# A change to a kernel

A Trainium2 kernel in raw Bass. Each change is traced through the code before it is run; then its result is given, and at the end why.

## The inputs

From the reference program:

~~~python
D_MODEL = 1024
BATCH = 1
SEQ = 256
DEPTH = 2
CHUNK = 64
N_MIXERS = 4
Q_BLOCK = 128
EPS = 1e-6
GMLP_CHUNK = 128
GMLP_WIDTH = 1024
GMLP_GROUPS = 8
GMLP_GROUP_DIM = GMLP_WIDTH // GMLP_GROUPS
DIFF_HEADS = 8
DIFF_HEAD_DIM = 64
DIFF_V_DIM = 2 * DIFF_HEAD_DIM
FOX_HEADS = 16
FOX_HEAD_DIM = 64
RNN_WIDTH = 1280
RNN_BLOCKS = 16
RNN_BLOCK_DIM = RNN_WIDTH // RNN_BLOCKS
RNN_CONV = 4
RGLRU_C = 8.0
D_FF = 2816
FFN_CONV = 3
REL_BUCKETS = 32
REL_MAX_DIST = 128
N_A = (DEPTH - 0 + N_MIXERS - 1) // N_MIXERS
N_B = (DEPTH - 1 + N_MIXERS - 1) // N_MIXERS
N_C = (DEPTH - 2 + N_MIXERS - 1) // N_MIXERS
N_D = (DEPTH - 3 + N_MIXERS - 1) // N_MIXERS
N_A_2 = DEPTH // 2
N_B_2 = DEPTH - N_A_2
POOL_WINDOWS = (2, 4, 8, 16)
POOL_GROUPS = len(POOL_WINDOWS)
GC = D_MODEL // POOL_GROUPS
N_HEADS = 16
HEAD_DIM = D_MODEL // N_HEADS
D_FF_2 = 4 * D_MODEL
_drawn_inputs = setup_inputs
def setup_inputs(seed=0):
    out = dict(first_inputs(seed))
    for name, value in second_inputs(seed + 1).items():
        if name != "x":
            out[name + "_2"] = value
    return out
def setup_inputs(seed=0):
    import zlib
    import numpy as np
    out = dict(_drawn_inputs(seed))
    spreads = {}
    factors = {'ffn_conv_b': 4.173, 'kv_norm_g_2': 2.983}
    for name, (base, spread) in spreads.items():
        noise = np.random.default_rng([zlib.crc32(name.encode()), seed]).standard_normal(out[name].shape)
        drawn = base * np.exp(spread * noise) if base else spread * noise
        out[name] = __import__('jax').numpy.asarray(drawn.astype(out[name].dtype))
    for name, factor in factors.items():
        out[name] = (out[name] * factor).astype(out[name].dtype)
    return out
~~~

## The kernel

This version passes the check below. Parts that the changes do not touch are left out, as marked.

~~~python
import math
from contextlib import ExitStack
import numpy as np
import concourse.bass as bass
from concourse import mybir
F32 = mybir.dt.float32
F32R = mybir.dt.float32r
ALU = mybir.AluOpType
ACT = mybir.ActivationFunctionType
AX = mybir.AxisListType
P = 128
T = 256
D = 1024
DT = D // P
NB = 4
EPS = 1e-6
FF = 2816
FT = FF // P
FI = FT // 2
F2 = 4096
MI = F2 // P // 2
UNIT = 16 * P
RAW = 3
CUT = 3
LAG = 2
TURN = 6
HD = 64
QK_SCALE = HD ** -0.5
LAMBDA_INIT = 0.8 - 0.6 * math.exp(-0.3)
WINDOWS = (2, 4, 8, 16)
PAD = 16
NEG = -1e30
BUCKETS = 32
REL = 384
KEYS = 3 * P
U_GMLP = 0
U_FFN0 = U_GMLP + 12
U_DIFF = U_FFN0 + 3 * FI
U_FFN1 = U_DIFF + 16
U_POOL = U_FFN1 + 3 * FI
U_MLP0 = U_POOL + 1
U_STICK = U_MLP0 + 2 * MI
U_MLP1 = U_STICK + 16
UNITS = U_MLP1 + 2 * MI
J_START, J_GMLP, J_FFN0, J_DIFF, J_FFN1, J_POOL, J_MLP0, J_STICK, J_MLP1 = range(-1, 8)
COLS = {}
_at = 0
for _name, _n in (("norm_g", 8 * DT), ("mix_pre", 2 * DT), ("mix_post", 2 * DT), ("mlp_pre", 2 * DT),
                  ("mlp_post", 2 * DT), ("kv_norm", DT), ("pool_scale", DT), ("sub_g", 1),
                  ("conv_b", 2 * 2 * FT), ("conv_w", 2 * 3 * 2 * FT), ("pool_edge", 4 * PAD)):
    COLS[_name] = _at
    _at += _n
NCOL = _at
STICK_AT = {2: 0, 3: 1, 4: 2, 5: 3, 7: 4, 8: 5, 10: 6, 11: 7}
LN_DONE = 11
ROW_LN_G, ROW_LN_B, ROW_BS, ROW_LAM = 0, D, 2 * D, 3 * D
NROW = 3 * D + 4 * HD
def norm_col(layer, n):
    return COLS["norm_g"] + (4 * layer + n) * DT
def build(nc, xT, cols, rows, ws, wsT, rel_bias, onehot, line_dram, lines_dram, out):
    ctx = ExitStack()
    with ctx:
        def sb(name, shape, dt=F32):
            return ctx.enter_context(nc.sbuf_tensor(name, shape, dt))
        def sem(name):
            return ctx.enter_context(nc.semaphore(name))
        raw = sb("raw", [P, RAW, UNIT])
        w_hi = sb("w_hi", [P, CUT, UNIT], F32R)
        w_lo = sb("w_lo", [P, CUT, UNIT], F32R)
# ... lines 70 to 88 left out
        bias = sb("bias", [P, 8, KEYS])
# ... lines 90 to 93 left out
        eps = sb("eps", [P, 1])
        table = sb("table", [P, 1])
# ... lines 96 to 103 left out
        def view(at, *shape):
            n = math.prod(shape)
            assert at + n <= 42 * 256
            v = region[:, at:at + n]
            if len(shape) == 2:
                return v.rearrange("p (a b) -> p a b", a=shape[0])
            if len(shape) == 3:
                return v.rearrange("p (a b c) -> p a b c", a=shape[0], b=shape[1])
            return v
        uT = view(0, DT, T)
        gv = view(2048, 2, D)
        row = view(4096, NROW)
        wst = view(4096 + NROW, 8, P)
        stats = view(4096 + NROW + 1024, 4, 6)
        mv = view(4096 + NROW + 1048, 2, 2)
        ln_sd = view(4096 + NROW + 1052, 2)
# ... lines 120 to 136 left out
        HW = T + 2
# ... lines 138 to 143 left out
        pz = view(4096, 2, D)
        band = view(6400, len(WINDOWS), KEYS)
        assert (5248 + 4 * T) <= 6400
        acc = ctx.enter_context(nc.psum_tensor("acc", [P, NB, 2 * T], F32))
        wk = ctx.enter_context(nc.psum_tensor("wk", [P, NB, 2 * T], F32))
        raw_landed = [sem(f"raw_landed{s}") for s in range(RAW)]
        hi_ready, lo_ready, unit_done = sem("hi_ready"), sem("lo_ready"), sem("unit_done")
        x_landed = [sem(f"x_landed{b}") for b in range(NB)]
        prm_landed = sem("prm_landed")
        row_landed = sem("row_landed")
        rel_landed = sem("rel_landed")
        consts_set = sem("consts_set")
        eps_set = sem("eps_set")
# ... lines 157 to 166 left out
        v_gelu, u_scaled, u_gelu = sem("v_gelu"), sem("u_scaled"), sem("u_gelu")
        ln_step, ln_sd_ready, spatial_done = sem("ln_step"), sem("ln_sd_ready"), sem("spatial_done")
        gate_step, gate_hi, gate_lo = sem("gate_step"), sem("gate_hi"), sem("gate_lo")
        wst_masked = sem("wst_masked")
# ... lines 171 to 196 left out
        def plus(c, k, it):
            return c if it is None else it * k + c
        def landed(eng, u, it=None):
            eng.wait_ge(raw_landed[u % RAW], plus(16 * (u // RAW + 1), 16 * (TURN // RAW), it))
        def split_hi(act, u, it=None):
            if u >= UNITS:
                return
            landed(act, u, it)
            if u >= CUT:
                act.wait_ge(unit_done, plus(u - CUT + 1, TURN, it))
            act.activation(w_hi[:, u % CUT, :], raw[:, u % RAW, :], ACT.Copy).then_inc(hi_ready, 1)
        def split_lo(dve, u, it=None):
            if u >= UNITS:
                return
            dve.wait_ge(hi_ready, plus(u + 1, TURN, it))
            dve.tensor_tensor(w_lo[:, u % CUT, :], raw[:, u % RAW, :], w_hi[:, u % CUT, :].bitcast(F32),
                              ALU.subtract).then_inc(lo_ready, 1)
        def ffn_units(base, i):
            a = base + (3 * i - 2 if i >= LAG else 2 * i)
            return a, a + 1, base + (3 * i + 6 if i < FI - LAG else 2 * FI + i)
        def mlp_units(base, i):
            return base + (2 * i - 2 if i >= LAG else i), base + (2 * i + 3 if i < MI - LAG else MI + i)
        GAINS = {
            J_START: (None, [norm_col(0, 0)]),
# ... lines 221 to 223 left out
            J_FFN1: (norm_col(1, 3), [COLS["mix_pre"]]),
            J_POOL: (None, [COLS["mlp_pre"]]),
            J_MLP0: (COLS["mlp_post"], [COLS["mix_pre"] + DT, COLS["kv_norm"]]),
            J_STICK: (COLS["mix_post"] + DT, [COLS["mlp_pre"] + DT]),
            J_MLP1: (COLS["mlp_post"] + DT, []),
        }
        LAST = {J_GMLP: U_FFN0 - 1, J_FFN0: U_DIFF - 1, J_DIFF: U_FFN1 - 1, J_FFN1: U_POOL - 1,
                J_POOL: U_POOL, J_MLP0: U_STICK - 1, J_STICK: U_MLP1 - 1, J_MLP1: UNITS - 1}
        def early_splits(n):
            last = LAST[n]
            return (last + CUT, last + CUT + 1) if n in (J_GMLP, J_DIFF, J_POOL, J_STICK) else (last + CUT,)
        ahi_before = {n: 8 * sum(bool(GAINS[m][1]) for m in range(J_START, n)) for n in GAINS}
        def post_gain(n, j):
            return pool_g[:, j:j + 1] if n == J_POOL else prm[:, GAINS[n][0] + j:GAINS[n][0] + j + 1]
# ... lines 238 to 241 left out
        def x_tile_ready(eng, n, j):
            if j < 2:
                eng.wait_ge(x_first, 2 * n + j + 1)
            else:
                eng.wait_ge(x_rest, (DT - 2) * n + j - 1)
        def group_mapped(eng, g):
            if g == NB - 1:
                eng.wait_ge(unit_done, U_POOL + 1)
            else:
                eng.wait_ge(pool_mapped, g + 1)
        def result(n):
            return wk if n in (J_GMLP, J_DIFF, J_STICK) else acc
        def stick_out(t):
            return wk[:, 3, 0:T] if t < DT - 2 else acc[:, t - (DT - 2), 0:T]
        def two(ap):
            return ap.rearrange("p (e t) -> p e t", e=2)
        block = ctx.enter_context(nc.Block())
        @block.sync
        def _(sp_):
            sp_.dma_start(prm[:, :], cols).then_inc(prm_landed, 16)
            for b in range(NB):
                sp_.dma_start(x[:, 2 * b:2 * b + 2, :], xT[:, 2 * b:2 * b + 2, :]).then_inc(x_landed[b], 16)
            for u in range(RAW):
                sp_.dma_start(raw[:, u, :], ws[u]).then_inc(raw_landed[u], 16)
            sp_.dma_start(relb[:, :], rel_bias).then_inc(rel_landed, 16)
            sp_.dma_start(hot[:, :], onehot).then_inc(rel_landed, 16)
            sp_.dma_start(row, rows.broadcast_to([P, NROW])).then_inc(row_landed, 16)
            sp_.dma_start(wst, wsT).then_inc(row_landed, 16)
            turns, rest = divmod(UNITS - RAW, TURN)
            with sp_.Fori(0, turns) as it:
                for c in range(TURN):
                    u = RAW + c
                    sp_.wait_ge(lo_ready, it * TURN + (u - RAW + 1))
                    sp_.dma_start(raw[:, u % RAW, :], ws[it * TURN + u]).then_inc(raw_landed[u % RAW], 16)
            for u in range(UNITS - rest, UNITS):
                sp_.wait_ge(lo_ready, u - RAW + 1)
                sp_.dma_start(raw[:, u % RAW, :], ws[u]).then_inc(raw_landed[u % RAW], 16)
            for b in range(NB):
                x_tile_ready(sp_, J_MLP1, 2 * b + 1)
                sp_.dma_start(out[:, 2 * b:2 * b + 2, :], x[:, 2 * b:2 * b + 2, :]).then_inc(out_stored, 16)
            sp_.wait_ge(out_stored, 16 * NB)
        @block.gpsimd
        def _(pool):
# ... lines 285 to 310 left out
            def junction(n):
                for j in range(2, DT):
                    pool.wait_ge(term_ready, DT * n + j + 1)
                    pool.tensor_tensor(x[:, j, :], x[:, j, :], sq_t[:, j, :], ALU.add).then_inc(x_rest, 1)
# ... lines 315 to 347 left out
            for g in range(len(WINDOWS)):
                for at in (0, T):
                    b = band[:, g, at:at + P]
                    pool.tensor_tensor(b, b, ident[:, :], ALU.subtract).then_inc(band_ready, 1)
            for n in (J_FFN1, J_POOL, J_MLP0, J_STICK, J_MLP1):
                junction(n)
        @block.tensor
        def _(pe):
            def three(o, w, wl, h, l, first, last):
                pe.matmul(o, w, h, start=first, stop=False, skip_group_check=True)
                pe.matmul(o, w, l, start=False, stop=False, skip_group_check=True)
                return pe.matmul(o, wl, h, start=False, stop=last, skip_group_check=True)
            def unit_feat(u, bank, hi=a_hi, lo=a_lo, it=None, x_at=None, x_sem=alo_ready):
                pe.wait_ge(lo_ready, plus(u + 1, TURN, it))
                wh = w_hi[:, u % CUT, :].rearrange("p (k m) -> p k m", k=DT)
                wl = w_lo[:, u % CUT, :].rearrange("p (k m) -> p k m", k=DT)
                for k in range(DT):
                    if x_at is not None:
                        pe.wait_ge(x_sem, x_at + k + 1)
                    for m in range(2):
                        c = slice(m * P, (m + 1) * P)
                        mm = three(wk[:, bank, m * T:(m + 1) * T], wh[:, k, c], wl[:, k, c],
                                   hi[:, k, :], lo[:, k, :], k == 0 and m == 0, k == DT - 1)
                mm.then_inc(unit_done, 1)
            def unit_token(u, bank, x_at=None, hi=a_hi, lo=a_lo, res=wk):
                pe.wait_ge(lo_ready, u + 1)
                wh = w_hi[:, u % CUT, :].rearrange("p (k m) -> p k m", k=DT)
                wl = w_lo[:, u % CUT, :].rearrange("p (k m) -> p k m", k=DT)
                for k in range(DT):
                    if x_at is not None:
                        pe.wait_ge(alo_ready, x_at + k + 1)
                    for n in range(2):
                        c = slice(n * P, (n + 1) * P)
                        mm = three(res[:, bank, n * T:(n + 1) * T], hi[:, k, c], lo[:, k, c],
                                   wh[:, k, :], wl[:, k, :], k == 0 and n == 0, k == DT - 1)
                mm.then_inc(unit_done, 1)
            def unit_down(u, k_hi, k_lo, first, it=None, res=acc):
                pe.wait_ge(lo_ready, plus(u + 1, TURN, it))
                wh = w_hi[:, u % CUT, :].rearrange("p (k m) -> p k m", k=2)
                wl = w_lo[:, u % CUT, :].rearrange("p (k m) -> p k m", k=2)
                for m in range(DT):
                    for kk in range(2):
                        c = slice(m * P, (m + 1) * P)
                        mm = three(res[:, m // 2, (m % 2) * T:(m % 2 + 1) * T], wh[:, kk, c], wl[:, kk, c],
                                   k_hi(kk), k_lo(kk), first and kk == 0 and m % 2 == 0, False)
                mm.then_inc(unit_done, 1)
            def bank_mean(n, b, mean):
                pe.wait_ge(acc_squared, NB * n + b + 1)
                for e in range(2):
                    mm = pe.matmul(mean, mean1[:, :], sq[:, b, e * T:(e + 1) * T],
                                   start=b == 0 and e == 0, stop=b == NB - 1 and e == 1, skip_group_check=True)
                if b == NB - 1:
                    mm.then_inc(mean_done, 1)
            def last_down(n, u, k_hi, k_lo, res=acc, mean=wk[:, 3, 0:T]):
# ... lines 402 to 404 left out
                for b in range(NB):
                    for m in (2 * b, 2 * b + 1):
                        c = slice(m * P, (m + 1) * P)
                        for kk in range(2):
                            mm = three(res[:, b, (m % 2) * T:(m % 2 + 1) * T], wh[:, kk, c], wl[:, kk, c],
                                       k_hi(kk), k_lo(kk), False, kk == 1)
                    mm.then_inc(unit_done if b == NB - 1 else bank_done, 1)
                    if b:
                        bank_mean(n, b - 1, mean)
                bank_mean(n, NB - 1, mean)
            def x_mean(n):
                pe.wait_ge(x_summed, n + 2)
                for e in range(2 if n != J_FFN1 else 0):
                    pe.matmul(wk[:, 3, 0:T], mean1[:, :], sq[:, 0, e * T:(e + 1) * T],
                              start=e == 0, stop=e == 1, skip_group_check=True)
                for tt in range(2):
                    for e in range(2):
                        mm = pe.matmul(wk[:, 3, T + tt:T + tt + 1], sq[:, 0, e * T + tt * P:e * T + (tt + 1) * P],
                                       mean1[:, 0:1], start=n == J_FFN1 and tt == 0 and e == 0, stop=e == 1,
                                       skip_group_check=True)
                mm.then_inc(mean2_done, 1)
            pe.wait_ge(consts_set, 9)
            def line_by_position():
                pe.wait_ge(rel_landed, 32)
                pe.matmul(wk[0:8, 2, 0:REL], relb[:, :], hot[:, :], start=True, stop=True).then_inc(line_made, 1)
            for q in range(4):
                unit_token(U_GMLP + q, q, x_at=0 if q == 0 else None, res=acc)
                if q == 0:
                    line_by_position()
                if q == 1:
                    x_mean(J_START)
            for q in range(4):
                if q == 2:
                    pe.wait_ge(line_copied, 1)
                if q == 3:
                    pe.wait_ge(sd2_ready, 1)
                unit_feat(U_GMLP + 4 + q, q)
            pe.wait_ge(ln_step, LN_DONE)
            pe.wait_ge(wst_masked, 1)
            for g in range(8):
                for n in range(2):
                    c = (g % 2) * T + n * P
                    mm = pe.matmul(acc[:, g // 2, c:c + P], gv[:, n, g * P:(g + 1) * P], wst[:, g, :],
                                   start=True, stop=True, skip_group_check=True)
                if g % 2:
                    mm.then_inc(spatial_done, 1)
            def b_pair(q):
                return lambda kk: b_hi[:, 2 * q + kk, :], lambda kk: b_lo[:, 2 * q + kk, :]
            for q in range(3):
                pe.wait_ge(gate_lo, q + 1)
                unit_down(U_GMLP + 8 + q, *b_pair(q), q == 0, res=wk)
            pe.wait_ge(gate_lo, 4)
            last_down(J_GMLP, U_GMLP + 11, *b_pair(3), res=wk, mean=acc[:, 0, 0:T])
            def ffn_up(l, base, i, it=None, x_at=None, mean_of=None):
                s = ffn[l]
                ua, ub, _ = ffn_units(base, i)
                if i >= 2:
                    pe.wait_ge(s["padded"], plus(2 * (i - 2) + 2, 4, it))
                unit_feat(ua, 2 * (i % 2), it=it, x_at=x_at)
                if mean_of is not None:
                    pe.wait_ge(sd2_ready, mean_of + 2)
                unit_feat(ub, 2 * (i % 2) + 1, it=it)
            def ffn_down(l, base, i, it=None):
                s = ffn[l]
                pe.wait_ge(s["hid_lo"], plus(i + 1, 2, it))
                unit_down(ffn_units(base, i)[2], *b_pair(i % 2), i == 0, it=it)
# ... lines 471 to 484 left out
            def diff_scores(h):
                e = h % 2
                if h >= 2:
                    pe.wait_ge(o_lo, h - 1)
                for m in range(2):
                    r = slice(HD * m, HD * m + HD)
                    pe.matmul(acc[:, 2 * e + m, 0:2 * P], qT[r, h, P:2 * P], kT[r, h, 0:2 * P],
                              start=True, stop=True, skip_group_check=True)
                    mm = pe.matmul(acc[:, 2 * e + m, 2 * P:3 * P], qT[r, h, 0:P], kT[r, h, 0:P],
                                   start=True, stop=True, skip_group_check=True)
                mm.then_inc(scores_done, 1)
            def diff_turn(h):
                e = h % 2
                pe.wait_ge(attn_ready, 2 * (h + 1))
                for b, c in enumerate((2, 0, 1)):
                    mm = pe.transpose(acc[:, 2 * e, b * P:(b + 1) * P], pr[:, e, c * P:(c + 1) * P], ident[:, :])
                mm.then_inc(attn_turned, 1)
            def diff_av(h):
                e = h % 2
                pe.wait_ge(attnT_ready, h + 1)
                v = slice(h * P, (h + 1) * P)
                pe.matmul(acc[:, 2 * e + 1, 0:P], prT[:, e, 0:P], av[:, 0, v],
                          start=True, stop=True, skip_group_check=True)
                pe.matmul(acc[:, 2 * e + 1, P:T], prT[:, e, P:2 * P], av[:, 0, v],
                          start=True, stop=False, skip_group_check=True)
                pe.matmul(acc[:, 2 * e + 1, P:T], prT[:, e, 2 * P:3 * P], av[:, 1, v],
                          start=False, stop=True, skip_group_check=True).then_inc(av_done, 1)
            def diff_back(j):
                for h in (2 * j, 2 * j + 1):
                    e = h % 2
                    pe.wait_ge(o_normed, 2 * (h + 1))
                    for n in range(2):
                        mm = pe.transpose(acc[:, 2 * e, n * P:(n + 1) * P], on[:, e, n * P:(n + 1) * P], ident[:, :])
                    mm.then_inc(o_turned, 1)
# ... lines 519 to 531 left out
            def scores_pair(j):
                pe.wait_ge(dq_ready, j + 1)
                pe.wait_ge(dk_ready, j + 1)
                diff_scores(2 * j)
                diff_scores(2 * j + 1)
            def outputs_pair(j):
                pe.wait_ge(dv_ready, 2 * (j + 1))
                for part in (diff_turn, diff_av):
                    part(2 * j)
                    part(2 * j + 1)
# ... lines 542 to 585 left out
            def mlp_up(l, base, i, it=None, x_at=None):
                s = mlp[l]
                if i >= 3:
                    pe.wait_ge(s["relu"], plus(i - 2, 3, it))
                unit_feat(mlp_units(base, i)[0], i % 3, it=it, x_at=x_at)
            def mlp_down(l, base, i, it=None):
                s = mlp[l]
                pe.wait_ge(s["hid_lo"], plus(i + 1, 3, it))
                unit_down(mlp_units(base, i)[1], *b_pair(i % 3), i == 0, it=it)
# ... lines 595 to 609 left out
            def stick_z(t):
                if t:
                    pe.wait_ge(z_masked, t)
                for e in range(2):
                    r = slice(HD * e, HD * e + HD)
                    pe.matmul(acc[:, e, 0:2 * P], kT[r, t, 0:P], qT[r, t, 0:2 * P],
                              start=True, stop=True, skip_group_check=True)
                    mm = pe.matmul(acc[:, e, 2 * P:3 * P], kT[r, t, P:2 * P], qT[r, t, P:2 * P],
                                   start=True, stop=True, skip_group_check=True)
                mm.then_inc(z_done, 1)
# ... lines 620 to 643 left out
            def stick_step(t):
                if t < DT:
                    stick_z(t)
                if 1 <= t <= DT:
                    stick_cum(t - 1)
                if t >= 2:
                    stick_av(t - 2)
# ... lines 651 to 662 left out
            def o_pair(q):
                return lambda kk: o_hi_t[:, 2 * q + kk, :], lambda kk: o_lo_t[:, 2 * q + kk, :]
# ... lines 665 to 675 left out
        def _(act):
            def hi_of(dst, src, done, **kw):
                act.activation(dst, src, ACT.Copy, **kw).then_inc(done, 1)
            def junction(n):
                last = LAST.get(n)
                if n == J_START:
                    act.wait_ge(prm_landed, 16)
                else:
                    act.activation(table[:, :], eps[:, :], ACT.Sqrt)
                    for b in range(NB):
                        if b == NB - 1 and n == J_POOL:
                            act.wait_ge(pool_done, 1)
                        elif b == NB - 1:
                            act.wait_ge(unit_done, last + 1)
                        else:
                            act.wait_ge(bank_done, (NB - 1) * n + b + 1)
                        if n == J_POOL:
                            for j in (2 * b, 2 * b + 1):
                                c = COLS["pool_scale"] + j
                                sqi = act.activation(sq_t[:, j, :], acc_t[:, j, :], ACT.Square, scale=prm[:, c:c + 1])
                        else:
                            sqi = act.activation(sq[:, b, :], result(n)[:, b, :], ACT.Square)
                        sqi.then_inc(acc_squared, 1)
                    act.wait_ge(mean_done, n + 1)
                    mean = {J_GMLP: acc[:, 0, 0:T], J_DIFF: acc[:, 0, 0:T], J_STICK: acc[:, 2, 0:T]}.get(n, wk[:, 3, 0:T])
                    act.activation(sd1[:, :], mean, ACT.Sqrt, bias=eps[:, 0:1]).then_inc(sd1_ready, 1)
                if n == J_MLP1:
                    return
                for g, dst, done in zip(GAINS[n][1], (a_hi, b_hi), (ahi_ready, bhi_ready)):
                    for j in range(DT):
                        if n == J_START:
                            act.wait_ge(x_landed[j // 2], 16)
                        elif dst is a_hi:
                            x_tile_ready(act, n, j)
                        hi_of(dst[:, j, :], x[:, j, :], done, scale=prm[:, g + j:g + j + 1])
                if n == J_START:
                    split_hi(act, 0)
                for b in range(NB):
                    if n > J_START:
                        x_tile_ready(act, n, 2 * b + 1)
                    act.activation(sq[:, b, :], x_b[:, b, :], ACT.Square).then_inc(x_squared, 1)
                for u in (1, 2) if n == J_START else early_splits(n):
                    split_hi(act, u)
                act.wait_ge(mean2_done, n + 2)
                c = slice(T if n == J_FFN1 else 0, T + 2)
                act.activation(sd2[:, c], wk[:, 3, c], ACT.Sqrt, bias=eps[:, 0:1]).then_inc(sd2_ready, 1)
                if n in (J_START, J_GMLP, J_DIFF):
                    act.activation(table[:, :], eps[:, :], ACT.Gelu_apprx_tanh)
            def token_copy(u, q, bank, dst, func, done, src=wk):
                act.wait_ge(unit_done, u + 1)
                for n in range(2):
                    act.activation(dst[:, n, q * T:(q + 1) * T], src[:, bank, n * T:(n + 1) * T], func,
                                   scale=rs2[:, T + n:T + n + 1]).then_inc(done, 1)
            act.wait_ge(eps_set, 1)
            junction(J_START)
            act.wait_ge(rs2_ready, 1)
            for q in range(4):
                split_hi(act, U_GMLP + q + CUT)
                token_copy(U_GMLP + q, q, q, gv, ACT.Gelu_apprx_tanh, v_gelu, src=acc)
            for q in range(4):
                split_hi(act, U_GMLP + 4 + q + CUT)
                act.wait_ge(u_scaled, q + 1)
                act.activation(uT[:, 2 * q:2 * q + 2, :], uT[:, 2 * q:2 * q + 2, :], ACT.Gelu_apprx_tanh)\
                   .then_inc(u_gelu, 1)
                if q == 0:
                    act.wait_ge(ln_step, 6)
                    act.activation(ln_sd, mv[:, :, 1], ACT.Sqrt, bias=eps[:, 0:1]).then_inc(ln_sd_ready, 1)
            for b in range(NB):
                act.wait_ge(gate_step, 2 * b + 2)
                hi_of(b_hi[:, 2 * b:2 * b + 2, :], two(sq[:, b, :]), gate_hi)
            act.wait_ge(lam_step, 2)
            act.activation(lam[:, 0:2], lam_s[:, :], ACT.Exp).then_inc(lam_exp, 1)
            for q in range(3):
                split_hi(act, U_GMLP + 8 + q + CUT)
            junction(J_GMLP)
            def ffn_step(l, base, i, it=None):
                s = ffn[l]
# ... lines 753 to 764 left out
                act.wait_ge(s["taps"], plus(8 * i + 8, 16, it))
                act.activation(gl[:, p:p + 2, :], cv[:, p:p + 2, 0, :], ACT.Gelu_apprx_tanh).then_inc(s["gelu"], 1)
                act.wait_ge(s["gated"], plus(i + 1, 2, it))
                if i >= 2:
# ... lines 769 to 772 left out
            def ffn_phase(l, base):
                for i in range(3):
                    ffn_step(l, base, i)
                with act.Fori(0, (FI - 3) // 2) as it:
                    ffn_step(l, base, 3, it)
                    ffn_step(l, base, 4, it)
                split_hi(act, ffn_units(base, FI - 2)[2] + CUT)
            ffn_phase(0, U_FFN0)
            junction(J_FFN0)
            def diff_exp(h):
                e = h % 2
                act.wait_ge(nmax_ready, h + 1)
                for qb, c in ((0, slice(0, 2 * P)), (1, slice(2 * P, 3 * P))):
                    for m in range(2):
                        s = sc_m[:, e, m, c]
                        k = 2 * qb + m
                        act.activation(s, s, ACT.Exp, bias=nmx[:, e, k:k + 1], accum_out=den[:, e, k:k + 1])\
                           .then_inc(exp_ready, 1)
            def diff_probs(h):
                act.wait_ge(attn_turned, h + 1)
                act.activation(prT[:, h % 2, :], acc[:, 2 * (h % 2), 0:KEYS], ACT.Copy).then_inc(attnT_ready, 1)
            def diff_squares(h):
                act.wait_ge(av_done, h + 1)
                for n in range(2):
                    k = 2 * h + n
                    act.activation(o_junk[:, k % 4, :], acc[:, 2 * (h % 2) + 1, n * P:(n + 1) * P], ACT.Square,
                                   accum_out=o_ss[:, k:k + 1]).then_inc(o_squared, 1)
            def diff_o_hi(j):
                for h in (2 * j, 2 * j + 1):
                    act.wait_ge(o_turned, h + 1)
                    hi_of(b_hi[:, h, :], acc[:, 2 * (h % 2), 0:T], o_hi, scale=sub_gain[:, 0:1])
            act.wait_ge(sub_ready, 1)
            def diff_outputs(j):
                for part in (diff_probs, diff_squares):
                    part(2 * j)
                    part(2 * j + 1)
# ... lines 809 to 849 left out
            def mlp_phase(l, base):
                for i in range(4):
                    mlp_step(l, base, i)
                peeled = 3 * (l == 1)
                with act.Fori(0, (MI - 4 - peeled) // 3) as it:
                    for i in (4, 5, 6):
                        mlp_step(l, base, i, it)
                for i in range(MI - peeled, MI):
                    mlp_step(l, base, i)
                split_hi(act, mlp_units(base, MI - 2)[1] + CUT)
# ... lines 860 to 896 left out
        def _(dve):
            def junction(n):
                last = LAST.get(n)
                posts = n > J_START
                pre = GAINS[n][1]
                def term(j):
                    dve.scalar_tensor_tensor(out=sq_t[:, j, :], in0=two(result(n)[:, j // 2, :])[:, j % 2, :],
                                             scalar=post_gain(n, j), in1=rs1[:, :], op0=ALU.mult, op1=ALU.mult)\
                       .then_inc(term_ready, 1)
                def add(j):
                    dve.wait_ge(term_ready, DT * n + j + 1)
                    dve.tensor_tensor(x[:, j, :], x[:, j, :], sq_t[:, j, :], ALU.add).then_inc(x_first, 1)
                def low(k, j):
                    hi, lo, got, done = ((a_hi, a_lo, ahi_ready, alo_ready), (b_hi, b_lo, bhi_ready, blo_ready))[k]
                    dve.wait_ge(got, (ahi_before[n] if k == 0 else 0) + j + 1)
                    dve.scalar_tensor_tensor(out=lo[:, j, :], in0=x[:, j, :], scalar=prm[:, pre[k] + j:pre[k] + j + 1],
                                             in1=hi[:, j, :].bitcast(F32), op0=ALU.mult, op1=ALU.subtract)\
                       .then_inc(done, 1)
                if posts:
                    dve.wait_ge(sd1_ready, n + 1)
                    dve.reciprocal(rs1[:, :], sd1[:, :]).then_inc(rs1_ready, 1)
                    dve.wait_ge(rs1_ready, n + 1)
                    term(0)
                    term(1)
                    add(0)
                    add(1)
                    for j in range(2, DT):
                        term(j)
                        if pre:
                            low(0, j - 2)
                    if pre:
                        low(0, DT - 2)
                        low(0, DT - 1)
                else:
                    dve.wait_ge(prm_landed, 16)
                    for j in range(DT):
                        dve.wait_ge(x_landed[j // 2], 16)
                        low(0, j)
                if n == J_MLP1:
                    return
                if n == J_START:
                    for u in range(CUT):
                        split_lo(dve, u)
                    dve.wait_ge(line_made, 1)
                    dve.tensor_copy(line[:, :], wk[0:8, 2, 0:REL]).then_inc(line_copied, 1)
                if len(pre) == 2:
                    for j in range(DT):
                        low(1, j)
                dve.wait_ge(x_squared, NB * (n + 1) + NB)
                dve.tensor_tensor(sq[:, 0, :], sq[:, 0, :], sq[:, 1, :], ALU.add).then_inc(x_partial, 1)
                dve.tensor_tensor(sq[:, 2, :], sq[:, 2, :], sq[:, 3, :], ALU.add).then_inc(x_partial, 1)
                dve.wait_ge(x_partial, 2 * (n + 1) + 2)
                dve.tensor_tensor(sq[:, 0, :], sq[:, 0, :], sq[:, 2, :], ALU.add).then_inc(x_summed, 1)
                if posts:
                    for u in early_splits(n):
                        split_lo(dve, u)
                dve.wait_ge(sd2_ready, n + 2)
                c = slice(T if n == J_FFN1 else 0, T + 2)
                dve.reciprocal(rs2[:, c], sd2[:, c]).then_inc(rs2_ready, 1)
                dve.wait_ge(rs2_ready, n + 2)
            def feat_copy(u, bank, dst, done):
                dve.wait_ge(unit_done, u + 1)
                dve.tensor_tensor(dst, two(wk[:, bank, :]), rs2_two, ALU.mult).then_inc(done, 1)
            dve.memset(eps[:, :], EPS).then_inc(eps_set, 1)
            junction(J_START)
            dve.wait_ge(row_landed, 32)
            dve.memset(wst[HD:P, :, 0:HD], 0.0).then_inc(wst_masked, 1)
            lam_row = row[:, ROW_LAM:ROW_LAM + 4 * HD].rearrange("p (a b d) -> p a b d", a=2, b=2)
            dve.tensor_tensor(lam_t[:, :, :], lam_row[:, :, 0, :], lam_row[:, :, 1, :], ALU.mult).then_inc(lam_step, 1)
            dve.wait_ge(lam_step, 1)
            dve.tensor_reduce(lam_s[:, :], lam_t[:, :, :], AX.X, ALU.add).then_inc(lam_step, 1)
            cs, cp = COLS["pool_scale"], COLS["mix_post"]
            dve.tensor_tensor(pool_g[:, :], prm[:, cs:cs + DT], prm[:, cp:cp + DT], ALU.mult).then_inc(pg_ready, 1)
            dve.tensor_scalar(sub_gain[:, :], prm[:, COLS["sub_g"]:COLS["sub_g"] + 1], 1.0 - LAMBDA_INIT, None,
                              ALU.mult).then_inc(sub_ready, 1)
            for q in range(4):
                split_lo(dve, U_GMLP + q + CUT)
            dve.wait_ge(v_gelu, 8)
            for n in range(2):
                for half in range(2):
                    dve.bn_stats(stats[:, 2 * n + half, :], gv[:, n, half * 512:(half + 1) * 512]).then_inc(ln_step, 1)
            dve.wait_ge(ln_step, 4)
            for n in range(2):
                dve.bn_aggr(mv[:, n, :], stats[:, 2 * n:2 * n + 2, :]).then_inc(ln_step, 1)
            def norm_v():
                dve.wait_ge(ln_sd_ready, 1)
                dve.reciprocal(ln_rs, ln_sd).then_inc(ln_step, 1)
                dve.wait_ge(ln_step, 7)
                for n in range(2):
                    dve.tensor_scalar(gv[:, n, :], gv[:, n, :], mv[:, n, 0:1], ln_rs[:, n:n + 1],
                                      ALU.subtract, ALU.mult).then_inc(ln_step, 1)
                for at, op, k in ((ROW_LN_G, ALU.mult, 9), (ROW_LN_B, ALU.add, 10)):
                    r = row[:, at:at + D].unsqueeze(1).broadcast_to([P, 2, D])
                    dve.wait_ge(ln_step, k)
                    dve.tensor_tensor(gv, gv, r, op).then_inc(ln_step, 1)
            for q in range(4):
                u = U_GMLP + 4 + q
                split_lo(dve, u + CUT)
                feat_copy(u, q, uT[:, 2 * q:2 * q + 2, :], u_scaled)
                if q == 0:
                    norm_v()
            dve.wait_ge(u_gelu, 4)
            for b in range(NB):
                dve.wait_ge(spatial_done, b + 1)
                bs = row[:, ROW_BS + 2 * b * P:ROW_BS + (2 * b + 2) * P].rearrange("p (g t) -> p g t", g=2)
                bs = bs.unsqueeze(2).broadcast_to([P, 2, 2, P])
                dve.tensor_tensor(sq[:, b, :].rearrange("p (g n t) -> p g n t", g=2, n=2),
                                  acc[:, b, :].rearrange("p (g n t) -> p g n t", g=2, n=2), bs, ALU.add)\
                   .then_inc(gate_step, 1)
                dve.wait_ge(gate_step, 2 * b + 1)
                dve.tensor_tensor(two(sq[:, b, :]), two(sq[:, b, :]), uT[:, 2 * b:2 * b + 2, :], ALU.mult)\
                   .then_inc(gate_step, 1)
                dve.wait_ge(gate_hi, b + 1)
                dve.tensor_tensor(b_lo[:, 2 * b:2 * b + 2, :], two(sq[:, b, :]), b_hi[:, 2 * b:2 * b + 2, :].bitcast(F32),
                                  ALU.subtract).then_inc(gate_lo, 1)
            dve.wait_ge(lam_exp, 1)
            dve.tensor_tensor(lam[:, 2:3], lam[:, 1:2], lam[:, 0:1], ALU.subtract).then_inc(lam_step, 1)
            dve.wait_ge(lam_step, 3)
            dve.tensor_scalar(lam[:, 3:4], lam[:, 2:3], -LAMBDA_INIT, None, ALU.add).then_inc(lam_step, 1)
            for q in range(3):
                split_lo(dve, U_GMLP + 8 + q + CUT)
            junction(J_GMLP)
# ... lines 1019 to 1046 left out
            def ffn_phase(l, base):
                dve.memset(hb[:, :, :, 0:2], 0.0).then_inc(ffn[l]["pad_zero"], 1)
                dve.wait_ge(ffn[l]["pad_zero"], 1)
                for i in range(3):
                    ffn_step(l, base, i)
                with dve.Fori(0, (FI - 3) // 2) as it:
                    ffn_step(l, base, 3, it)
                    ffn_step(l, base, 4, it)
                split_lo(dve, ffn_units(base, FI - 2)[2] + CUT)
# ... lines 1056 to 1085 left out
            def diff_norm(j):
                dve.wait_ge(o_rms, j + 1)
                for h in (2 * j, 2 * j + 1):
                    for n in range(2):
                        c = slice(n * P, (n + 1) * P)
                        dve.tensor_scalar(on[:, h % 2, c], acc[:, 2 * (h % 2) + 1, c],
                                          o_rs[:, 2 * h + n:2 * h + n + 1], None, ALU.mult).then_inc(o_normed, 1)
            def diff_o_lo(j):
                for h in (2 * j, 2 * j + 1):
                    dve.wait_ge(o_hi, h + 1)
                    dve.scalar_tensor_tensor(out=b_lo[:, h, :], in0=acc[:, 2 * (h % 2), 0:T], scalar=sub_gain[:, 0:1],
                                             in1=b_hi[:, h, :].bitcast(F32), op0=ALU.mult, op1=ALU.subtract)\
                       .then_inc(o_lo, 1)
# ... lines 1099 to 1145 left out
            def mlp_phase(l, base):
                for i in range(4):
                    mlp_step(l, base, i)
                peeled = 3 * (l == 1)
                with dve.Fori(0, (MI - 4 - peeled) // 3) as it:
                    for i in (4, 5, 6):
                        mlp_step(l, base, i, it)
                for i in range(MI - peeled, MI):
                    mlp_step(l, base, i)
                split_lo(dve, mlp_units(base, MI - 2)[1] + CUT)
# ... lines 1156 to 1199 left out
def bucket_of(rel):
    half = BUCKETS // 2
    exact = half // 2
    n = np.abs(rel)
    nf = np.maximum(n, 1).astype(np.float32)
    large = exact + (np.log(nf / np.float32(exact)) / np.float32(math.log(128 / exact))
                     * np.float32(half - exact)).astype(np.int32)
    return np.where(rel > 0, half, 0) + np.where(n < exact, n, np.minimum(large, half - 1))
def up_units(w, tiles):
    t = w.reshape(DT, P, -1, P)[:, :, np.asarray(tiles).reshape(-1), :]
    t = t.reshape(DT, P, -1, 2 * P)
    return np.ascontiguousarray(t.transpose(2, 1, 0, 3)).reshape(-1, P, UNIT)
def down_units(w):
    t = w.reshape(-1, 2, P, D)
    return np.ascontiguousarray(t.transpose(0, 2, 1, 3)).reshape(-1, P, UNIT)
def mlp_order(up, down, per):
    n = len(down)
    up = up.reshape(n, per, P, UNIT)
    parts = list(up[:LAG])
    for i in range(LAG, n):
        parts += [up[i], down[i - LAG:i - LAG + 1]]
    return parts + [down[n - LAG:]]
def kernel(**inputs):
# ... lines 1223 to 1239 left out
    ws = np.concatenate(parts)
    assert ws.shape == (UNITS, P, UNIT)
    def by_tile(v):
        return v.reshape(-1, P).T
# ... lines 1244 to 1261 left out
    args = {k: nc.dram_tensor(k, v.shape, F32, kind="ExternalInput").ap() for k, v in arrays.items()}
    line_dram = nc.dram_tensor("line_dram", (8, REL), F32, kind="Internal").ap()
    lines_dram = nc.dram_tensor("lines_dram", (P, 8 * REL), F32, kind="Internal").ap()
    out = nc.dram_tensor("out", (P, DT, T), F32, kind="ExternalOutput").ap()
# ... lines 1266 to 1270 left out
~~~

## The check

Each version is built for the chip and then run in the instruction-level simulator with its race detector on. The run must end, and the outputs must be finite and agree with the reference within bounds. A version can fail by a data race, a semaphore race, a deadlock, NaN or inf, wrong values, a read of memory that it has not written, or a refusal by the build. The simulator fills memory that was never written with NaN and refuses most reads of bytes that still belong to an earlier tile. The race detector takes semaphore waits and drains, with what follows from them, as order. Queue order serves between TensorE's matmuls and transposes, except in the row-tile case below; on another engine it does not order a compute instruction's write after an earlier compute instruction's read, whatever the distance. It also counts as data races, when nothing orders them, two engines on one PSUM bank and 32-partition quadrant, reads included; two matmuls from different row tiles of one tiling mode into one bank and quadrant; and two Pool instructions in which different Q7 cores both read or both write the same 16 partitions, the cores being counted from each operand's start partition. A wait on an engine's compute instruction covers its earlier compute instructions. Most reads of SBUF or PSUM bytes last written under another tensor's name are refused, padding included.

## Change 1, to the kernel above

~~~diff
--- before.py
+++ after.py
@@ -42,6 +42,9 @@
 U_STICK = U_MLP0 + 2 * MI
 U_MLP1 = U_STICK + 16
 UNITS = U_MLP1 + 2 * MI
+PIECES = 4
+PIECED = 2
+PIECE = UNIT // PIECES
 J_START, J_GMLP, J_FFN0, J_DIFF, J_FFN1, J_POOL, J_MLP0, J_STICK, J_MLP1 = range(-1, 8)
 COLS = {}
 _at = 0
@@ -147,6 +150,8 @@
         acc = ctx.enter_context(nc.psum_tensor("acc", [P, NB, 2 * T], F32))
         wk = ctx.enter_context(nc.psum_tensor("wk", [P, NB, 2 * T], F32))
         raw_landed = [sem(f"raw_landed{s}") for s in range(RAW)]
+        piece_landed = [[sem(f"piece_landed{u}_{c}") for c in range(PIECES - 1)] for u in range(PIECED)]
+        piece_hi, piece_lo = sem("piece_hi"), sem("piece_lo")
         hi_ready, lo_ready, unit_done = sem("hi_ready"), sem("lo_ready"), sem("unit_done")
         x_landed = [sem(f"x_landed{b}") for b in range(NB)]
         prm_landed = sem("prm_landed")
@@ -211,6 +216,18 @@
             dve.wait_ge(hi_ready, plus(u + 1, TURN, it))
             dve.tensor_tensor(w_lo[:, u % CUT, :], raw[:, u % RAW, :], w_hi[:, u % CUT, :].bitcast(F32),
                               ALU.subtract).then_inc(lo_ready, 1)
+        def piece_hi_of(act, u, c):
+            act.wait_ge(piece_landed[u][c] if c < PIECES - 1 else raw_landed[u], 16)
+            at = slice(c * PIECE, (c + 1) * PIECE)
+            act.activation(w_hi[:, u, at], raw[:, u, at], ACT.Copy).then_inc(piece_hi if c < PIECES - 1 else hi_ready, 1)
+        def piece_lo_of(dve, u, c):
+            if c < PIECES - 1:
+                dve.wait_ge(piece_hi, (PIECES - 1) * u + c + 1)
+            else:
+                dve.wait_ge(hi_ready, u + 1)
+            at = slice(c * PIECE, (c + 1) * PIECE)
+            dve.tensor_tensor(w_lo[:, u, at], raw[:, u, at], w_hi[:, u, at].bitcast(F32), ALU.subtract)\
+               .then_inc(piece_lo if c < PIECES - 1 else lo_ready, 1)
         def ffn_units(base, i):
             a = base + (3 * i - 2 if i >= LAG else 2 * i)
             return a, a + 1, base + (3 * i + 6 if i < FI - LAG else 2 * FI + i)
@@ -227,7 +244,7 @@
             J_STICK: (COLS["mix_post"] + DT, [COLS["mlp_pre"] + DT]),
             J_MLP1: (COLS["mlp_post"] + DT, []),
         }
-        LAST = {J_GMLP: U_FFN0 - 1, J_FFN0: U_DIFF - 1, J_DIFF: U_FFN1 - 1, J_FFN1: U_POOL - 1,
+        LAST = {J_START: -1, J_GMLP: U_FFN0 - 1, J_FFN0: U_DIFF - 1, J_DIFF: U_FFN1 - 1, J_FFN1: U_POOL - 1,
                 J_POOL: U_POOL, J_MLP0: U_STICK - 1, J_STICK: U_MLP1 - 1, J_MLP1: UNITS - 1}
         def early_splits(n):
             last = LAST[n]
@@ -259,9 +276,14 @@
         @block.sync
         def _(sp_):
             sp_.dma_start(prm[:, :], cols).then_inc(prm_landed, 16)
-            for b in range(NB):
-                sp_.dma_start(x[:, 2 * b:2 * b + 2, :], xT[:, 2 * b:2 * b + 2, :]).then_inc(x_landed[b], 16)
-            for u in range(RAW):
+            for u in range(PIECED):
+                for c in range(PIECES):
+                    if u == 0:
+                        sp_.dma_start(x[:, 2 * c:2 * c + 2, :], xT[:, 2 * c:2 * c + 2, :]).then_inc(x_landed[c], 16)
+                    at = slice(c * PIECE, (c + 1) * PIECE)
+                    done = piece_landed[u][c] if c < PIECES - 1 else raw_landed[u]
+                    sp_.dma_start(raw[:, u, at], ws[u][:, at]).then_inc(done, 16)
+            for u in range(PIECED, RAW):
                 sp_.dma_start(raw[:, u, :], ws[u]).then_inc(raw_landed[u], 16)
             sp_.dma_start(relb[:, :], rel_bias).then_inc(rel_landed, 16)
             sp_.dma_start(hot[:, :], onehot).then_inc(rel_landed, 16)
@@ -370,10 +392,16 @@
                                    hi[:, k, :], lo[:, k, :], k == 0 and m == 0, k == DT - 1)
                 mm.then_inc(unit_done, 1)
             def unit_token(u, bank, x_at=None, hi=a_hi, lo=a_lo, res=wk):
-                pe.wait_ge(lo_ready, u + 1)
+                if u >= PIECED:
+                    pe.wait_ge(lo_ready, u + 1)
                 wh = w_hi[:, u % CUT, :].rearrange("p (k m) -> p k m", k=DT)
                 wl = w_lo[:, u % CUT, :].rearrange("p (k m) -> p k m", k=DT)
                 for k in range(DT):
+                    if u < PIECED and k % 2 == 0:
+                        if k < DT - 2:
+                            pe.wait_ge(piece_lo, (PIECES - 1) * u + k // 2 + 1)
+                        else:
+                            pe.wait_ge(lo_ready, u + 1)
                     if x_at is not None:
                         pe.wait_ge(alo_ready, x_at + k + 1)
                     for n in range(2):
@@ -427,6 +455,16 @@
             def line_by_position():
                 pe.wait_ge(rel_landed, 32)
                 pe.matmul(wk[0:8, 2, 0:REL], relb[:, :], hot[:, :], start=True, stop=True).then_inc(line_made, 1)
+            def spatial():
+                pe.wait_ge(ln_step, LN_DONE)
+                pe.wait_ge(wst_masked, 1)
+                for g in range(8):
+                    for n in range(2):
+                        c = (g % 2) * T + n * P
+                        mm = pe.matmul(acc[:, g // 2, c:c + P], gv[:, n, g * P:(g + 1) * P], wst[:, g, :],
+                                       start=True, stop=True, skip_group_check=True)
+                    if g % 2:
+                        mm.then_inc(spatial_done, 1)
             for q in range(4):
                 unit_token(U_GMLP + q, q, x_at=0 if q == 0 else None, res=acc)
                 if q == 0:
@@ -438,16 +476,8 @@
                     pe.wait_ge(line_copied, 1)
                 if q == 3:
                     pe.wait_ge(sd2_ready, 1)
+                    spatial()
                 unit_feat(U_GMLP + 4 + q, q)
-            pe.wait_ge(ln_step, LN_DONE)
-            pe.wait_ge(wst_masked, 1)
-            for g in range(8):
-                for n in range(2):
-                    c = (g % 2) * T + n * P
-                    mm = pe.matmul(acc[:, g // 2, c:c + P], gv[:, n, g * P:(g + 1) * P], wst[:, g, :],
-                                   start=True, stop=True, skip_group_check=True)
-                if g % 2:
-                    mm.then_inc(spatial_done, 1)
             def b_pair(q):
                 return lambda kk: b_hi[:, 2 * q + kk, :], lambda kk: b_lo[:, 2 * q + kk, :]
             for q in range(3):
@@ -708,13 +738,15 @@
                         elif dst is a_hi:
                             x_tile_ready(act, n, j)
                         hi_of(dst[:, j, :], x[:, j, :], done, scale=prm[:, g + j:g + j + 1])
-                if n == J_START:
-                    split_hi(act, 0)
+                        if n == J_START and j % 2:
+                            piece_hi_of(act, 0, j // 2)
                 for b in range(NB):
                     if n > J_START:
                         x_tile_ready(act, n, 2 * b + 1)
                     act.activation(sq[:, b, :], x_b[:, b, :], ACT.Square).then_inc(x_squared, 1)
-                for u in (1, 2) if n == J_START else early_splits(n):
+                for c in range(PIECES if n == J_START else 0):
+                    piece_hi_of(act, 1, c)
+                for u in early_splits(n):
                     split_hi(act, u)
                 act.wait_ge(mean2_done, n + 2)
                 c = slice(T if n == J_FFN1 else 0, T + 2)
@@ -727,22 +759,32 @@
                     act.activation(dst[:, n, q * T:(q + 1) * T], src[:, bank, n * T:(n + 1) * T], func,
                                    scale=rs2[:, T + n:T + n + 1]).then_inc(done, 1)
             act.wait_ge(eps_set, 1)
+            act.activation(table[:, :], eps[:, :], ACT.Copy)
             junction(J_START)
             act.wait_ge(rs2_ready, 1)
             for q in range(4):
-                split_hi(act, U_GMLP + q + CUT)
+                if q < 3:
+                    split_hi(act, U_GMLP + q + CUT)
                 token_copy(U_GMLP + q, q, q, gv, ACT.Gelu_apprx_tanh, v_gelu, src=acc)
-            for q in range(4):
-                split_hi(act, U_GMLP + 4 + q + CUT)
+            act.wait_ge(ln_step, 6)
+            act.activation(ln_sd, mv[:, :, 1], ACT.Sqrt, bias=eps[:, 0:1]).then_inc(ln_sd_ready, 1)
+            act.activation(table[:, :], eps[:, :], ACT.Gelu_apprx_tanh)
+            def gelu_u(q):
                 act.wait_ge(u_scaled, q + 1)
                 act.activation(uT[:, 2 * q:2 * q + 2, :], uT[:, 2 * q:2 * q + 2, :], ACT.Gelu_apprx_tanh)\
                    .then_inc(u_gelu, 1)
-                if q == 0:
-                    act.wait_ge(ln_step, 6)
-                    act.activation(ln_sd, mv[:, :, 1], ACT.Sqrt, bias=eps[:, 0:1]).then_inc(ln_sd_ready, 1)
-            for b in range(NB):
+            def gate_high(b):
                 act.wait_ge(gate_step, 2 * b + 2)
                 hi_of(b_hi[:, 2 * b:2 * b + 2, :], two(sq[:, b, :]), gate_hi)
+            split_hi(act, U_GMLP + 3 + CUT)
+            for q in range(3):
+                split_hi(act, U_GMLP + 4 + q + CUT)
+                gelu_u(q)
+            for b in range(3):
+                gate_high(b)
+            split_hi(act, U_GMLP + 7 + CUT)
+            gelu_u(3)
+            gate_high(3)
             act.wait_ge(lam_step, 2)
             act.activation(lam[:, 0:2], lam_s[:, :], ACT.Exp).then_inc(lam_exp, 1)
             for q in range(3):
@@ -932,11 +974,14 @@
                     for j in range(DT):
                         dve.wait_ge(x_landed[j // 2], 16)
                         low(0, j)
+                        if j % 2:
+                            piece_lo_of(dve, 0, j // 2)
                 if n == J_MLP1:
                     return
                 if n == J_START:
-                    for u in range(CUT):
-                        split_lo(dve, u)
+                    for c in range(PIECES):
+                        piece_lo_of(dve, 1, c)
+                    split_lo(dve, 2)
                     dve.wait_ge(line_made, 1)
                     dve.tensor_copy(line[:, :], wk[0:8, 2, 0:REL]).then_inc(line_copied, 1)
                 if len(pre) == 2:
@@ -969,11 +1014,14 @@
             dve.tensor_tensor(pool_g[:, :], prm[:, cs:cs + DT], prm[:, cp:cp + DT], ALU.mult).then_inc(pg_ready, 1)
             dve.tensor_scalar(sub_gain[:, :], prm[:, COLS["sub_g"]:COLS["sub_g"] + 1], 1.0 - LAMBDA_INIT, None,
                               ALU.mult).then_inc(sub_ready, 1)
-            for q in range(4):
-                split_lo(dve, U_GMLP + q + CUT)
-            dve.wait_ge(v_gelu, 8)
-            for n in range(2):
-                for half in range(2):
+            for half in range(2):
+                if half == 0:
+                    split_lo(dve, U_GMLP + CUT)
+                    split_lo(dve, U_GMLP + 1 + CUT)
+                else:
+                    split_lo(dve, U_GMLP + 2 + CUT)
+                dve.wait_ge(v_gelu, 4 * half + 4)
+                for n in range(2):
                     dve.bn_stats(stats[:, 2 * n + half, :], gv[:, n, half * 512:(half + 1) * 512]).then_inc(ln_step, 1)
             dve.wait_ge(ln_step, 4)
             for n in range(2):
@@ -989,14 +1037,9 @@
                     r = row[:, at:at + D].unsqueeze(1).broadcast_to([P, 2, D])
                     dve.wait_ge(ln_step, k)
                     dve.tensor_tensor(gv, gv, r, op).then_inc(ln_step, 1)
-            for q in range(4):
-                u = U_GMLP + 4 + q
-                split_lo(dve, u + CUT)
-                feat_copy(u, q, uT[:, 2 * q:2 * q + 2, :], u_scaled)
-                if q == 0:
-                    norm_v()
-            dve.wait_ge(u_gelu, 4)
-            for b in range(NB):
+            def scale_u(q):
+                feat_copy(U_GMLP + 4 + q, q, uT[:, 2 * q:2 * q + 2, :], u_scaled)
+            def gate(b):
                 dve.wait_ge(spatial_done, b + 1)
                 bs = row[:, ROW_BS + 2 * b * P:ROW_BS + (2 * b + 2) * P].rearrange("p (g t) -> p g t", g=2)
                 bs = bs.unsqueeze(2).broadcast_to([P, 2, 2, P])
@@ -1004,11 +1047,27 @@
                                   acc[:, b, :].rearrange("p (g n t) -> p g n t", g=2, n=2), bs, ALU.add)\
                    .then_inc(gate_step, 1)
                 dve.wait_ge(gate_step, 2 * b + 1)
+                dve.wait_ge(u_gelu, b + 1)
                 dve.tensor_tensor(two(sq[:, b, :]), two(sq[:, b, :]), uT[:, 2 * b:2 * b + 2, :], ALU.mult)\
                    .then_inc(gate_step, 1)
+            def gate_low(b):
                 dve.wait_ge(gate_hi, b + 1)
                 dve.tensor_tensor(b_lo[:, 2 * b:2 * b + 2, :], two(sq[:, b, :]), b_hi[:, 2 * b:2 * b + 2, :].bitcast(F32),
                                   ALU.subtract).then_inc(gate_lo, 1)
+            norm_v()
+            split_lo(dve, U_GMLP + 3 + CUT)
+            for q in range(3):
+                scale_u(q)
+                split_lo(dve, U_GMLP + 4 + q + CUT)
+            for b in range(3):
+                gate(b)
+                if b:
+                    gate_low(b - 1)
+            gate_low(2)
+            scale_u(3)
+            split_lo(dve, U_GMLP + 7 + CUT)
+            gate(3)
+            gate_low(3)
             dve.wait_ge(lam_exp, 1)
             dve.tensor_tensor(lam[:, 2:3], lam[:, 1:2], lam[:, 0:1], ALU.subtract).then_inc(lam_step, 1)
             dve.wait_ge(lam_step, 3)
~~~

### Trace

1. Hunks in order.
- Constants: PIECES = 4, PIECED = 2, PIECE = 512 columns.
- New semaphores `piece_landed[2][3]`, `piece_hi`, `piece_lo`.
- `piece_hi_of`, `piece_lo_of`: split `raw[:, u]` into `w_hi`, `w_lo` by pieces; the last piece uses `raw_landed`, `hi_ready`, `lo_ready`.
- `LAST[J_START] = -1`.
- SP: units 0 and 1 load in four DMAs each.
- `unit_token`: per-piece waits for u < 2.
- PE: `spatial()` moves ahead of `unit_feat(7, 3)`; it writes `acc` banks 0-3.
- ACT junction: pieces of units 0 and 1, then `early_splits(n)`.
- ACT main: two new writes of `table`; `ln_sd` earlier; splits and gates reordered.
- DVE junction: pieces, `split_lo(dve, 2)`.
- DVE `bn_stats` by halves; `norm_v`, `scale_u`, `gate`, `gate_low` reordered.

2. DMA counts. Each piece has its own semaphore. `raw_landed[0]` still receives 16 for unit 0, now from piece 3 alone, so `landed` for unit 3 still waits for 32. Can the reload of slot 0 overtake a read of pieces 0-2? SP waits on `lo_ready >= 1`, raised by DVE's piece 3, which follows its pieces 0-2; a wait on an engine's compute instruction covers its earlier compute instructions. That piece waited on `hi_ready >= 1`, ACT's last piece. Both readers are covered.

3. Piece counts. `piece_hi` runs 1-3 for unit 0 and 4-6 for unit 1; the wait `3*u + c + 1` matches. `w_hi` as (k m) with k = 8 gives 256 columns per k, so piece c holds k = 2c and 2c+1. In `unit_token` u = 0: k = 0, 2, 4 wait on `piece_lo` 1, 2, 3 and k = 6 on `lo_ready >= 1`. For u = 1 the values are 4, 5, 6 and `lo_ready >= 2`. `w_hi` is covered through DVE's wait on `piece_hi`. The counts agree.

4. `early_splits(J_START)`. With last = -1 and J_START outside the tuple, it returns `(2,)`. ACT now calls `split_hi(act, 2)`, giving `hi_ready` = 3. On DVE the later call is guarded by `if posts:`, false at J_START, so unit 2 gets one `split_lo` only. The ACT split order is 0, 1, 2, 3, 4, 5, 6, 7, 8, 9, 10, 11, 12, 13; the DVE order is the same. The counters keep their meaning.

5. Can the start cycle? ACT: `hi_of` j = 0, 1, piece (0,0), and so on, needing only DMAs. DVE: `low(0, j)` on `ahi_ready`, pieces on `piece_hi`. ACT does the `x_squared` squares before unit 1's pieces, and none of these waits on DVE. PE: unit 0, line, unit 1, `x_mean` on `x_summed >= 1`, which DVE raises after `split_lo(2)` and `line_made`. ACT has done `split_hi(2)` before it waits on `mean2_done`. Every wait is reachable.

6. The v phase. ACT: split 3 (`unit_done >= 1`), copy 0, split 4, copy 1, split 5 (`unit_done >= 3`), copy 2, copy 3 (`unit_done >= 4`). DVE: lo 3, lo 4, `v_gelu >= 4`, two `bn_stats` on columns 0-511 (written by q = 0, 1), lo 5, `v_gelu >= 8`, two more. ACT's writes for q = 2, 3 touch columns 512-1023, disjoint from the first reads. `ln_step`: 4 after stats, 6 after `bn_aggr`, 7 after the reciprocal, 9, 10, 11 = LN_DONE. ACT waits for 6, writes `ln_sd`; DVE's `norm_v` waits on `ln_sd_ready`. Unit 3 needs only `lo_ready >= 4`, already raised. No cycle here.

7. The u phase. ACT: split 6 (`unit_done >= 4`), split 7 (`>= 5`), `gelu_u(0)`, split 8 (`>= 6`), `gelu_u(1)`, split 9 (`>= 7`), `gelu_u(2)`, `gate_high` 0-2, split 10 (`>= 8`). DVE: lo 6, `scale_u(0)`, lo 7, `scale_u(1)`, lo 8, `scale_u(2)` (`unit_done >= 7`), lo 9. PE: units 4, 5, 6 need `lo_ready` 5, 6, 7; then `spatial()`, then unit 7 needs 8. Unit 6 waits for lo 6, which precedes `scale_u(0)`. Split 9 needs raw unit 9, issued at `lo_ready >= 7`. `gate(b)` needs `spatial_done`, which PE raises before unit 7, and `u_gelu >= b + 1`. `scale_u(3)` needs unit 7 only. The down units wait on `gate_lo` 1-4 and `lo_ready` 9-12; lo 10 precedes `gate(3)`. The sequence completes.

8. PSUM `acc`. `spatial()` writes the banks that `token_copy` read. `ln_step >= 11` follows DVE's `v_gelu >= 8`, which covers all eight copies. DVE reads bank b after `spatial_done >= b + 1`, while PE writes later banks only. `gate` overwrites `sq`, read by PE in `x_mean`; the `spatial_done` wait covers earlier PE instructions.

9. PSUM `wk`. `unit_down(8)` writes all four `wk` banks. Its guard is `gate_lo >= 1`, and `gate_low(0)` now comes before `scale_u(3)`, which reads `wk` bank 3. Is that read ordered? `unit_down(8)` also waits on `lo_ready >= 9`, raised by lo 8, which precedes `scale_u(2)` and `scale_u(3)`. `gate_lo >= 1` covers `scale_u(0..2)`. Before the change `gate_lo >= 1` followed `u_gelu >= 4` and all four `feat_copy` calls; now neither of PE's waits follows `scale_u(3)`. DVE reads bank 3 after `unit_done >= 8`. PE, done with unit 7, enters `unit_down(8)` and at m = 6, 7 writes `res[:, 3, ...]` with res = `wk`. DVE's read is ordered after unit 7 and before nothing in unit 8. The Trainium skill, page "PSUM — Partial Sum Buffer", states that a TensorE write and a VectorE read of one bank and quadrant collide, and the check counts it. The write also destroys the values to be read. This is a data race, fixed in the program's waits.

10. `table` writes. The new `act.activation(table, eps, ACT.Copy)` carries no increment. The next write, the Gelu at the end of `junction(J_START)`, follows `mean2_done >= 1`, which descends from `x_squared` increments on later ACT instructions, so it is covered. The second new write follows `ln_step >= 6`, which descends from `v_gelu`, raised after the previous `table` write. Both pairs are ordered.

11. Remaining ACT and DVE pairs. `gate_high(b)` writes `b_hi` after `gate_step >= 2b + 2`; with `gate(0..3)` in order the counts 1-8 hold. `gate_low(b)` waits on `gate_hi >= b + 1`. Split 10 overwrites slot 1 after `unit_done >= 8`, unit 7's end. `last_down` is partly left out and is not relied on.

12. Weighing. No deadlock, count mismatch or illegal operand was found; eight more semaphores are small against the 256 on the core, of which some are reserved. One fault stands: PE's write of `wk` bank 3 in `unit_down(U_GMLP + 8)` against DVE's read in `scale_u(3)`, with no wait between them. `gate_lo >= 2` and `>= 3` for units 9 and 10 also precede `scale_u(3)`, but unit 10's `lo_ready >= 11` follows it; units 8 and 9 stay exposed. Wrong values in `uT` would be a later consequence. The forecast is a data race reported in the gMLP phase.

Verdict before the run: it fails with a data race (chance of passing: 4 in 100).

### Result

The version failed with a data race.

~~~text
PsumBankConflict: PSUM bank conflict (core 0): PE WRITE(wk) and the earlier DVE READ(wk) both use PSUM bank 7, partitions 0-31, and nothing orders them: the earlier instruction is DVE instruction #59 and engine PE is only synchronized with DVE instructions through #54.
Prior Instruction I-7713 : DVE TensorTensor wait:S[unit_done]>=8 out=[dt.float32@region_set+1536:[[10752, 128], [1, 512]]] in=[dt.float32@wk_set+1536:[[2048, 128], [1, 512]], dt.float32@rs2_set:[[258, 128], [0, 2], [1, 256]]] op=AluOpType.mult  update:S[u_scaled]++1
Current Instruction I-802 :  PE Matmult out=[dt.float32@wk_set+1536:[[2048, 128], [1, 256]]] in=[dt.float32r@b_hi_set:[[2048, 128], [1, 256]], dt.float32r@w_hi_set+4864:[[6144, 128], [1, 128]]] start_tensor_calc=True stop_tensor_calc=False tile_size=(128, 128) tile_position=(0, 0) 
~~~

## Trying a fix

Step 9 found this fault. DVE #59 is the multiply in `scale_u(3)`, and #54 is `gate_low(0)`. I-802 starts at `w_hi` column 4864, slot 2 plus 768, so it is unit 8 at m = 6. PE lacks a wait for the fourth `u_scaled`.

~~~diff
--- before.py
+++ after.py
@@ -481,4 +481,5 @@
             def b_pair(q):
                 return lambda kk: b_hi[:, 2 * q + kk, :], lambda kk: b_lo[:, 2 * q + kk, :]
+            pe.wait_ge(u_scaled, 4)
             for q in range(3):
                 pe.wait_ge(gate_lo, q + 1)
~~~

The fourth `u_scaled` comes from the DVE multiply that reads `wk` bank 3, so unit 8 and everything after it on PE follow that read. No cycle arises: `scale_u(3)` and the DVE work ahead of it need PE only up to unit 7, already issued. No count changes. The remaining risk is a second fault that this one hid, perhaps in the left-out lines of `last_down` or the later phases; the printed waits show none. Chance of passing: 90 in 100.

The patched version passed the check.

The pass confirms that the wait orders the reported pair and that no deadlock follows; the patched version was not run on a chip. The patch cures the fault and keeps the reorder. It gives up one overlap: unit 8's matmuls into `wk` banks 0 to 2 could run before `scale_u(3)`, since only m = 6 and 7 write bank 3. A wait inside `unit_down`, ahead of m = 6, would also serve.

## Why change 1 failed

The deciding rule is the check's: accesses by two engines to one PSUM bank and quadrant need an order that comes from semaphore waits or drains. The Trainium skill, page "PSUM — Partial Sum Buffer", gives a collision error and wrong data for a TensorE write beside a VectorE read, so a chip is exposed too. Before the change, `dve.wait_ge(u_gelu, 4)` and all four `feat_copy` calls preceded the first `gate_lo` increment, so PE's first `gate_lo` wait covered the read.

The trace in hindsight. Step 9 decided it, by testing both of PE's waits before `unit_down(8)` against the new DVE order. Step 12's note that unit 9 (`gate_lo >= 2`, `lo_ready >= 10`) is exposed as well holds in the code; it is the same fault, and the one wait of the patched version precedes all three `unit_down` calls. The patched version keeps the new `table` writes and the piece counts, so steps 2, 3 and 10 agree with the check. The deciding lines are all printed; step 7's `lo_ready` count of 12, for unit 11 in `last_down`, rests on left-out lines.

To carry over. When a reorder moves a PSUM read later on its engine, take the next matmul that writes that bank and check that a wait at or before it on its engine follows that read: the count is raised by the read, by a later compute instruction or drain of the reader, or by another engine's instruction that itself comes after a wait on one of these. A wait that covered the read only through the old instruction order stops covering it once the read has moved past the instruction that raises the count.
